# A change to a kernel

A Trainium2 kernel in raw Bass. Each change is traced through the code before it is run; then its result is given, and at the end why.

## The inputs

From the reference program:

~~~python
D_MODEL = 1024
BATCH = 1
SEQ = 512
DEPTH = 1
MEM_TOKENS = 256
N_MEM_HEADS = 4
DH_MEM = 128
MEM_WIDTH = N_MEM_HEADS * DH_MEM
N_DIFF_HEADS = 8
DH_DIFF = 64
DIFF_Q_WIDTH = N_DIFF_HEADS * 2 * DH_DIFF
DIFF_V_WIDTH = N_DIFF_HEADS * 2 * DH_DIFF
Q_BLOCK = 128
POOL_WINDOWS = (2, 4, 8, 16)
POOL_GROUPS = len(POOL_WINDOWS)
POOL_GROUP_WIDTH = 128
POOL_WIDTH = POOL_GROUPS * POOL_GROUP_WIDTH
N_BRANCHES = 3
IN_COLS = 2 * DIFF_Q_WIDTH + DIFF_V_WIDTH + POOL_WIDTH + MEM_WIDTH + N_BRANCHES * D_MODEL
D_FF = 2816
CONV_WIDTH = 3
NORM_EPS = 1e-6
DEPTH_2 = 2
GRID_W = 64
CTX_LEN = 256
HEAD_DIM = 64
ROPE_THETA = 10000.0
EPS = 1e-6
NEG_INF = -1e30
ATTN_SCALE = HEAD_DIM ** -0.5
A_HEADS = 8
A_KV_HEADS = 2
B_HEADS = 8
B_KV_HEADS = 2
B_WINDOW = 128
C_WIDTH = 512
C_CONV = 31
D_HEADS = 8
NA_KH = 8
NA_KW = 16
A_Q = A_HEADS * HEAD_DIM
A_KV = A_KV_HEADS * HEAD_DIM
B_Q = B_HEADS * HEAD_DIM
B_KV = B_KV_HEADS * HEAD_DIM
D_W = D_HEADS * HEAD_DIM
EVEN_IN = sum(EVEN_WIDTHS)
def setup_inputs(seed=0):
    out = dict(first_inputs(seed))
    for name, value in second_inputs(seed + 1).items():
        if name != "x":
            out[name + "_2"] = value
    return out
def setup_inputs(seed=0):
    import zlib
    import numpy as np
    out = dict(_drawn_inputs(seed))
    spreads = {}
    factors = {'lambda_k1': 3.181,
     'lambda_q2': 3.335,
     'norm_mem': 8.0,
     'conv_b': 3.311,
     'ctx_2': 5.928,
     'mod_b_2': 8.0,
     'norm_g_2': 8.0,
     'a_q_gain_2': 8.0,
     'a_k_gain_2': 8.0,
     'b_sink_2': 8.0,
     'c_dw_b_2': 42.828,
     'c_ln_g_2': 22.424,
     'c_ln_b_2': 57.481,
     'd_rpb_2': 8.0}
    for name, (base, spread) in spreads.items():
        noise = np.random.default_rng([zlib.crc32(name.encode()), seed]).standard_normal(out[name].shape)
        drawn = base * np.exp(spread * noise) if base else spread * noise
        out[name] = __import__('jax').numpy.asarray(drawn.astype(out[name].dtype))
    for name, factor in factors.items():
        out[name] = (out[name] * factor).astype(out[name].dtype)
    return out
~~~

## The kernel

This version passes the check below. Parts that the changes do not touch are left out, as marked.

~~~python
import math
from contextlib import contextmanager
import numpy as np
import concourse.bass as bass
from concourse import mybir
from concourse.alu_op_type import AluOpType as ALU
F32 = mybir.dt.float32
F32R = mybir.dt.float32r
ACT = mybir.ActivationFunctionType
AX = mybir.AxisListType.X
P = 128
EPS = 1e-6
D_MODEL, SEQ, MEM, CTX = 1024, 512, 256, 256
# ... lines 14 to 16 left out
ALL = CTX + SEQ
# ... lines 18 to 23 left out
HEAD = 64
# ... lines 25 to 41 left out
def near_columns():
# ... lines 43 to 48 left out
    rows_ = r_k - r
    used = np.concatenate([none == 0, none > 0, none == 0], 1)
    return (np.concatenate([outer_q, none, inner_q], 1), np.concatenate([outer_k, none, inner_k], 1),
            np.concatenate([rows_, none, rows_], 1), used)
def shape_tables():
    f = np.float32
    t = {}
    t["ident"] = np.eye(P, dtype=f)
# ... lines 57 to 65 left out
    half = HEAD // 2
    freqs = 10000.0 ** (-np.arange(0, half, 2, dtype=f) / half)
    ang = np.concatenate([(tok // GRID_W).astype(f)[:, None] * freqs, (tok % GRID_W).astype(f)[:, None] * freqs], -1)
    pair = (np.arange(P) % HEAD) // 2
# ... lines 70 to 79 left out
    same = np.arange(P)[:, None] // HEAD == np.arange(P)[None, :] // HEAD
    t["head_block"] = (same / HEAD).astype(f)
    t["head_gather"] = np.ascontiguousarray(t["head_block"][:, ::HEAD])
# ... lines 83 to 96 left out
    def by(self, *event):
        event = event if len(event) > 1 else event[0]
        assert self.n < len(self.events) and self.events[self.n] == event, (self.name, event, self.events[self.n:self.n + 2])
        self.n += 1
        return self.sem, 1
ONE = lambda n: [1] * n
GATED_POOL = [1, 1, 2] * 4
JOBS = [("up_", ONE(4)), ("q", ONE(8)), ("k", ONE(8)), ("v", [0, 4] * 4), ("pg", GATED_POOL), ("qm", ONE(4)), ("km", ONE(4)),
# ... lines 105 to 107 left out
        ("u0", ONE(4)), ("u1", ONE(4)), ("dq", ONE(4)), ("dk", ONE(4)), ("dv", [0, 6] * 2), ("dg", ONE(4)), ("cg", ONE(4)),
        ("wo3", ONE(8))]
BY_ACT = dict(up_="-A-A", q="A" * 8, k="A" * 8, v="A" * 16, pg="AA--" * 4, qm="-A-A", km="-A-A", vm="-A-A", agt="AA--" * 4,
              mg="AA--" * 4, wo="A" * 8, dn="A" * 8, qA="AAAA", qB="AAAA", u0="--AA", u1="--AA", dq="AAAA", dk="AAAA",
              dv="A" * 12)
BY_DVE = dict(up_="D-D-", qm="D-D-", km="D-D-", vm="D-D-", qB="DDDD", wo2="D" * 8, u0="DD--", u1="DD--", cg="DDDD", wo3="D" * 8)
# ... lines 114 to 120 left out
def build(nc, a):
    PE, ACTE, DVE, POOL, SP = nc.tensor, nc.scalar, nc.vector, nc.gpsimd, nc.sync
# ... lines 123 to 137 left out
    ident = sb("ident", [P, P])
# ... lines 139 to 143 left out
    inv_wide = nc.alloc_sbuf_tensor_at("inv_wide", [P, 2, P], F32, offset=base[0])
# ... lines 145 to 159 left out
    ps = nc.alloc_psum_tensor("ps", [P, 8 * 512], F32)
    def bank(b, n=512, off=0, parts=P):
        return ps[0:parts, b * 512 + off:b * 512 + off + n]
# ... lines 163 to 225 left out
    mprobsT = [put(f"probsT{n}", [P, MEM]) for n in range(2)]
# ... lines 227 to 243 left out
    for x_ in "AB":
# ... lines 245 to 321 left out
    def signal(name, events):
        signals.append(Signal(nc, name, events))
        return signals[-1]
    first_chunk, n_chunks, chunk_last, round_after, n_tiles = {}, 0, [], {}, {}
    for job, ends in JOBS:
        first_chunk[job], u = n_chunks, 0
        for c, n in enumerate(ends):
# ... lines 329 to 334 left out
            else:
                chunk_last.append((job, u + n - 1))
                if not (job == "qA" and c >= 3 or job == "up" and (c < 3 or c == 43) or (job, c) in (("u0", 3), ("wo2", 7))):
                    round_after[job, u] = n_chunks + c + 3 + (job in ("qA", "up", "wo2", "u0", "cg", "wo3"))
# ... lines 339 to 410 left out
    exped = signal("exped", units)
    turned = signal("turned", units)
    inverted = signal("inverted", units)
    copied_dve = signal("copied_dve", units)
    copied_act = signal("copied_act", units)
    weighted = signal("weighted", units)
# ... lines 417 to 434 stand in the diff
    ts_hi = signal("ts_hi", ts_events)
    ts_lo = signal("ts_lo", ts_events)
    windows = signal("windows", range(4))
    pooled = signal("pooled", range(4))
    pool_hi = signal("pool_hi", range(4))
    pool_lo = signal("pool_lo", range(4))
# ... lines 441 to 503 left out
    def in_ring(name, tiles, emptied, banks=(0, 1, 2, 3)):
        for u in range(tiles):
# ... lines 506 to 537 left out
    for name, n in (("u0", 4), ("u1", 4), ("dq", 4), ("dk", 4), ("dv", 12), ("cg", 4), ("wo3", 8)):
# ... lines 539 to 561 left out
    D = D_MODEL
# ... lines 563 to 565 left out
    SOURCES = dict(
# ... lines 567 to 580 left out
        u0=at_cols(od, 0, 256) + at_cols(od, 512, 768), u1=at_cols(od, 256, 512) + at_cols(od, 768, 1024),
# ... lines 582 to 603 left out
    def act_round(c):
# ... lines 605 to 610 left out
        ACTE.activation(whi[:, p, 0:n], raw[:, p, 0:n], ACT.Copy).then_inc(*chunk_hi.by(c))
# ... lines 612 to 684 left out
    def mm3(out, whi_, wlo_, xhi_, xlo_, first, last, flip=False):
        for n, (w, x) in enumerate(((wlo_, xhi_), (whi_, xlo_), (whi_, xhi_))):
            l, r = (x, w) if flip else (w, x)
            ins = PE.matmul(out, l, r, start=first and n == 0, stop=last and n == 2)
# ... lines 689 to 692 left out
    def pe_tile(job, u, xs, hi, lo, kt, ready=None, order=None):
        b = ring_bank(job, u)
        wait_bank(job, u)
        for n, (xh, xl, tok_) in enumerate(xs):
            for i, k in enumerate(order or range(kt)):
                if ready:
                    ready(n, k)
                ins = mm3(bank(b + (1 if job == "vB" else 4) * n, tok_), hi[:, k], lo[:, k], xh[:, k, 0:tok_], xl[:, k, 0:tok_],
# ... lines 701 to 707 left out
    def pe_gemm(job, xs, ready=None, after_tile=None, first=0, order=None, tiles=None):
        for u in range(first, tiles or len(SOURCES[job])):
            c = first_chunk[job] + u
            PE.wait_ge(*chunk_lo(c))
            hi, lo = chunk_views(c)
            for _ in pe_tile(job, u, xs, hi, lo, DT, ready if u == 0 else None, order):
# ... lines 714 to 716 left out
    def pe_gated_branch(job, bx, kt, before_branch, ready):
        for j in range(4):
            c = first_chunk[job] + len(SOURCES[job]) // 4 * j
            for i in range(2):
                PE.wait_ge(*chunk_lo(c + i))
                hi, lo = chunk_views(c + i)
                for _ in pe_tile(job, 4 * j + i, X, hi, lo, DT):
# ... lines 724 to 726 left out
            for i in range(2):
                n = c + 2 + (i if kt == DT else 0)
                PE.wait_ge(*chunk_lo(n))
                hi, lo = [w[:, :, (i * P if kt < DT else 0):(i * P if kt < DT else 0) + P] for w in chunk_views(n)]
                for _ in pe_tile(job, 4 * j + 2 + i, bx, hi, lo, kt, ready if j == i == 0 else None):
                    yield
    def pe_gemm_tokens(job, lhs, after_pair=None):
        for p in range(len(SOURCES[job]) // 2):
            c = first_chunk[job] + 2 * p
            PE.wait_ge(*chunk_lo(c + 1))
            hi, lo = pair_views(c)
            for n, (xh, xl, blk) in enumerate(lhs):
# ... lines 739 to 742 left out
                for k in range(DT):
                    ins = mm3(out, hi[:, k], lo[:, k], xh[:, k, ts], xl[:, k, ts], k == 0, k == DT - 1, flip=True)
# ... lines 745 to 775 left out
    def act_copy(job, u, dst, src, scale=1.0):
        ACTE.wait_ge(*tile_done(job, u))
        ACTE.activation(dst, src, ACT.Copy, scale=scale).then_inc(*freed_act.by(job, u))
# ... lines 779 to 820 left out
    def pe_ctx_back(t):
        b, at = ctx_back_bank(t)
        for k in range(CB):
            ins = PE.transpose(bank(b, P, at + k * P), cin2[:, k, t * P:(t + 1) * P], ident[:])
        ins.then_inc(*fm_turned.by("c", t))
    def act_ctx_back(t):
        b, at = ctx_back_bank(t)
        ACTE.wait_ge(*fm_turned("c", t // 2 * 2 + 1))
        ACTE.activation(cT[:, t, :], bank(b, CTX, at), ACT.Copy).then_inc(*fm_act.by("c", t))
    def pe_token_to_split(name, block, n, first):
        for t in range(n):
            PE.wait_ge(*first(t))
            wait_bank(name, t)
            for k in range(NB):
                ins = PE.transpose(bank(ring_bank(name, t), P, k * P), block(t, k), ident[:])
            ins.then_inc(*ts_turned.by(name, t))
    def act_token_to_split(name, hi, n, gain=None):
        for t in range(n):
            ACTE.wait_ge(*ts_turned(name, t))
            if gain is None:
                ACTE.activation(hi[:, t, :], bank(ring_bank(name, t)), ACT.Copy).then_inc(*ts_hi.by(name, t))
# ... lines 842 to 844 left out
    def dve_token_to_split(name, hi, lo, n, gain=None):
        for t in range(n):
            DVE.wait_ge(*ts_hi(name, t))
            if gain is None:
                DVE.tensor_tensor(lo[:, t, :], bank(ring_bank(name, t)), f(hi[:, t, :]),
                                  ALU.subtract).then_inc(*ts_lo.by(name, t))
            else:
                DVE.scalar_tensor_tensor(lo[:, t, :], bank(ring_bank(name, t)), gain, f(hi[:, t, :]),
# ... lines 853 to 859 left out
    def pe_sum_squares(name, between={}):
        for t in range(DT):
# ... lines 862 to 864 left out
            for b in range(NB):
                ins = PE.matmul(bank(7, 1, b), wsq[name][t % 2][:, b * P:(b + 1) * P], ones[:, 0:1],
                                start=t == 0 and b == 0, stop=t == DT - 1, skip_group_check=True)
# ... lines 868 to 883 left out
    def pe_sum_of_sum(name, sum_, last):
        PE.wait_ge(*last)
        nb = tokens(name) // P
        for b in range(nb):
            ins = PE.matmul(bank(sum_bank(name), 1, b), sum_[:, b * P:(b + 1) * P], ones[:, 0:1], start=b == 0, stop=True,
                            skip_group_check=True)
        ins.then_inc(*sqsum.by(name, DT - 1))
    def pe_sum_and_last(name, of, waits):
        for n, (rows, wait) in enumerate(zip((acc[of], asq[of][(DT - 1) % 2]), waits)):
            PE.wait_ge(*wait)
            for b in range(NB):
                ins = PE.matmul(bank(7, 1, b), rows[:, b * P:(b + 1) * P], ones[:, 0:1], start=n == b == 0, stop=n == 1,
                                skip_group_check=True)
# ... lines 897 to 910 left out
    def pe_spread(name, b):
        PE.wait_ge(*rstd(name))
        nb = tokens(name) // P
        for k in range(nb):
            ins = PE.matmul(bank(b, P, k * P), statistics(name)[1][:, k:k + 1].to_broadcast([P, P]), ident[:])
# ... lines 916 to 922 left out
    def act_apply(name, hi, shift_of=None, beside=lambda t: None):
        n = tokens(name)
        to, of = orders(name)
        for t in range(DT):
            beside(t)
            ACTE.wait_ge(*n_scaled(name, t))
            if shift_of is None:
                ACTE.activation(hi[:, t, 0:n], wtmp[name][t % 3][:], ACT.Copy).then_inc(*n_hi.by(name, t))
# ... lines 931 to 933 left out
    def dve_apply(name, src, hi, lo, b, gain_of, shift_of=None):
        n = tokens(name)
        to, of = orders(name)
        def low(t):
            DVE.wait_ge(*n_hi(name, t))
            h = f(hi[:, t, 0:n])
            if shift_of is None:
                DVE.tensor_tensor(lo[:, t, 0:n], wtmp[name][t % 3][:], h, ALU.subtract).then_inc(*n_lo.by(name, t))
# ... lines 942 to 980 left out
    def sp_start():
        for b in range(NB):
            SP.dma_start(xin[:, b, :], a["x"][0][b * P:(b + 1) * P, :]).then_inc(x_landed[b], 16)
            if b == 0:
                SP.dma_start(ident[:], a["t_ident"]).then_inc(ident_landed, 16)
# ... lines 986 to 1034 left out
    def dve_diag_of_rows(name, b, dst):
# ... lines 1036 to 1039 left out
        DVE.tensor_scalar(dst, ident[:], rstd_[:, b:b + 1], None, ALU.mult).then_inc(*diag.by(name, b))
# ... lines 1041 to 1070 left out
    def pe_columns():
# ... lines 1072 to 1074 left out
        for g in range(n_groups):
            PE.transpose(bank(4 + g, P), rows[:, g, :], ident[:]).then_inc(*cols_turned.by(g))
# ... lines 1077 to 1080 left out
    def act_columns():
        for g in range(n_groups):
            ACTE.wait_ge(*cols_turned(g))
            ACTE.activation(cols[:, g * P:(g + 1) * P], bank(4 + g, P), ACT.Copy).then_inc(*cols_set.by(g))
# ... lines 1085 to 1160 left out
    def pe_attention(x_, us, probs, probsT, before=lambda s: None):
        n = len(us)
        for s in range(n + 4):
# ... lines 1164 to 1174 left out
            if s < n:
# ... lines 1176 to 1179 left out
                for off, w, q_, k_ in u["scores"]:
                    ins = PE.matmul(ps[:, b * 512 + off:b * 512 + off + w], q_, k_, start=True, stop="added" not in u,
                                    skip_group_check="added" in u)
                for off, w, q_, k_ in u.get("added", ()):
                    ins = PE.matmul(ps[:, b * 512 + off:b * 512 + off + w], q_, k_, start=False, stop=True,
                                    skip_group_check=True)
# ... lines 1186 to 1202 left out
    def dve_attention(x_, us, probsT, scale=1.0, before=lambda s: None):
        n = len(us)
        for s in range(n + 4):
# ... lines 1206 to 1235 left out
            if 0 <= s - 2 < n:
                t, u = s - 2, us[s - 2]
                half = (u["n"] // P + 1) // 2 * P
# ... lines 1239 to 1249 left out
                DVE.tensor_copy(probsT[t % 2][:, 0:half], bank(4, half)).then_inc(*copied_dve.by(x_, t))
            yield
    def act_attention(x_, us, probs, probsT, scale=1.0, before=lambda s: None):
        n = len(us)
        for s in range(n + 4):
# ... lines 1255 to 1269 left out
            if 0 <= s - 2 < n:
                t, w = s - 2, us[s - 2]["n"]
                half = (w // P + 1) // 2 * P
# ... lines 1273 to 1275 left out
                ACTE.activation(probsT[t % 2][:, half:w], bank(5, w - half), ACT.Copy).then_inc(*copied_act.by(x_, t))
# ... lines 1277 to 1360 left out
    def act_diff():
        for s in range(N_D + 7):
# ... lines 1363 to 1370 left out
            if 0 <= s - 3 < N_D:
# ... lines 1372 to 1375 left out
                ACTE.activation(aT[u % 2][:, 0:n], bank(6, n), ACT.Copy).then_inc(*d_copied.by(u))
# ... lines 1377 to 1419 left out
    def act_gated_branch(job, after=lambda u: None, before_branch=lambda: None):
# ... lines 1421 to 1434 left out
    def dve_gated_branch(job, after=lambda u: None, before_branch=lambda: None):
# ... lines 1436 to 1554 left out
    def act_branches():
        ACTE.wait_ge(*d_squared(N_D - 1))
        ACTE.activation(hrms, hs, ACT.Sqrt, scale=1.0 / P, bias=eps).then_inc(*head_rms.by(0))
# ... lines 1558 to 1562 left out
        def split(u):
            if u % 4 >= 2:
# ... lines 1565 to 1568 left out
                ACTE.activation(ahi[:, t, :], mixT[:, t, :], ACT.Copy, scale=0.5).then_inc(*mx_hi.by(t))
# ... lines 1570 to 1605 left out
    def act_mix():
        def evict(u):
            b = bank(ring_bank("wo", u))
            ACTE.wait_ge(*tile_done("wo", u))
            if u == DT - 1:
                ACTE.wait_ge(*summed("mix", u - 2))
                ACTE.activation(asq["mix"][u % 2][:], b, ACT.Square).then_inc(*last_square.by("mix"))
                ACTE.activation(yT[:, u, :], b, ACT.Copy).then_inc(*freed_act.by("wo", u))
# ... lines 1614 to 1637 left out
        ACTE.activation(up_scale[:], bank(5), ACT.Copy).then_inc(*scale_set.by(0))
# ... lines 1639 to 1663 left out
    def pe_up_first():
        views = [chunk_views(first_chunk["up"] + u) for u in range(UP_FIRST)]
        for k in range(DT):
# ... lines 1667 to 1669 left out
            for u, (hi, lo) in enumerate(views):
# ... lines 1671 to 1673 left out
                ins = mm3(bank(ring_bank("up", u)), hi[:, k], lo[:, k], hhi[:, k, :], hlo[:, k, :], k == 0, k == DT - 1)
# ... lines 1675 to 1678 left out
    def pe_ffn():
# ... lines 1680 to 1685 left out
        for c in range(24):
            u, kk = divmod(c, 3)
            PE.wait_ge(*chunk_lo(first_chunk["dn"] + c))
            hi, lo = chunk_views(first_chunk["dn"] + c)
            if kk == 0:
                wait_bank("dn", u)
            for k in range(min(8, FT - 8 * kk)):
# ... lines 1693 to 1695 left out
                ins = mm3(bank(ring_bank("dn", u)), hi[:, k, :], lo[:, k, :], fhi[:, kf, :], flo[:, kf, :], kf == 0,
# ... lines 1697 to 1710 left out
    def pe_c_turn(t):
# ... lines 1712 to 1715 left out
        for k in range(CB):
            ins = PE.transpose(bank(6 + t % 2, P, k * P), cin[:, k, t * P:(t + 1) * P], ident[:])
        ins.then_inc(*c_turned.by(t))
    def pe_qa_ctx(u):
        c = first_chunk["qA"] + u
        PE.wait_ge(*chunk_lo(c))
        hi, lo = chunk_views(c)
# ... lines 1723 to 1726 left out
        for k in range(DT):
            if u == 0:
                PE.wait_ge(*c_lo(k))
            ins = mm3(bank(4 + u % 2, CTX), hi[:, k, :], lo[:, k, :], chi[:, k, :], clo[:, k, :], k == 0, k == DT - 1)
# ... lines 1731 to 1733 left out
    def act_ffn():
# ... lines 1735 to 1747 left out
        def finish(n):
# ... lines 1749 to 1755 left out
            else:
                ACTE.wait_ge(*ffn_prod(j))
                ACTE.activation(fhi[:, j, :], w, ACT.Copy).then_inc(*ffn_hi.by(j))
# ... lines 1759 to 1763 left out
        def evict_down(c):
# ... lines 1765 to 1775 left out
            if u == DT - 1:
                ACTE.wait_ge(*summed("down", u - 2))
                ACTE.activation(asq["down"][u % 2][:], b, ACT.Square).then_inc(*last_square.by("down"))
                ACTE.activation(ydn[:, u, :], b, ACT.Copy).then_inc(*freed_act.by("dn", u))
                return
            ACTE.activation(ydn[:, u, :], b, ACT.Copy)
# ... lines 1782 to 1789 left out
    def act_c_rms():
        rms_, _ = statistics("c0")
        ACTE.wait_ge(ctx_landed, 16)
        for b in range(CB):
            act_step(ACTE.activation(ps[:, 6 * 512:8 * 512], cin[:, b, :], ACT.Square, accum_out=hs[:, 16 + b:17 + b]))
# ... lines 1795 to 1804 left out
    def act_c(t):
# ... lines 1806 to 1814 left out
        ACTE.activation(chi[:, t, :], c_work(t), ACT.Copy).then_inc(*c_hi.by(t))
# ... lines 1816 to 1902 left out
    def pe_turn_values(x_, b):
        PE.wait_ge(*kv_taken(x_, 1))
        for k in range(ALL // P):
            ins = PE.transpose(bank(b + k // 4, P, k % 4 * P), vT_[x_][:, k * P:(k + 1) * P], ident[:])
        ins.then_inc(*v_turned.by(x_))
    def act_keys_values(x_, u):
# ... lines 1909 to 1913 left out
        ACTE.activation(dst[:, CTX:], bank(b), ACT.Copy)
        ACTE.activation(dst[:, 0:CTX], bank(7 if job == "vB" else 4 + b, CTX), ACT.Copy).then_inc(*kv_taken.by(x_, u))
        act_round(first_chunk[job] + 3)
    def act_values(x_, b):
        ACTE.wait_ge(*v_turned(x_))
        for n in range(2):
            first, last = 4 * n, min(4 * n + 4, ALL // P)
            ins = ACTE.activation(v3[x_][:, first:last, :], bank(b + n, (last - first) * P).rearrange("p (k n) -> p k n", n=P),
                                  ACT.Copy)
        ins.then_inc(*v_taken.by(x_))
    def pe_even_projections():
        at = pe_qa_ctx(3)
        views = [chunk_views(first_chunk["qA"] + u) for u in range(4)]
        for t in range(DT):
            PE.wait_ge(*squared("hx0", t))
            for b in range(NB):
                ins = PE.matmul(bank(7, 1, b), wsq["hx0"][t % 2][:, b * P:(b + 1) * P], ones[:, 0:1],
                                start=t == 0 and b == 0, stop=t == DT - 1, skip_group_check=True)
# ... lines 1932 to 1948 left out
        def qa_step(u, k):
            hi, lo = views[u]
            ins = mm3(bank(ring_bank("qA", u)), hi[:, k, :], lo[:, k, :], hhi[:, k, :], hlo[:, k, :], k == 0, k == DT - 1)
# ... lines 1952 to 2019 left out
    def act_even_projections():
        def take_ctx(u):
            ACTE.wait_ge(*qa_ctx(u))
            ACTE.activation(qT3["A"][:, u, 0:CTX], bank(4 + u % 2, CTX), ACT.Copy).then_inc(*qa_ctx_taken.by(u))
# ... lines 2024 to 2032 left out
        def evict_a(u):
# ... lines 2034 to 2037 left out
            ACTE.activation(qT3["A"][:, u, CTX:], bank(ring_bank("qA", u)), ACT.Copy).then_inc(*freed_act.by("qA", u))
# ... lines 2039 to 2049 left out
        ACTE.activation(qinv, bank(6, 48), ACT.Sqrt, bias=eps, scale=1.0).then_inc(*qk_rms.by("queries"))
# ... lines 2051 to 2054 left out
        ACTE.activation(k_rms[:], ps[:, 6 * 512:6 * 512 + ALL], ACT.Sqrt, bias=eps, scale=1.0).then_inc(*qk_rms.by("keys"))
# ... lines 2056 to 2058 left out
        at = act_take("qB", lambda u: act_copy("qB", u, qT3["B"][:, u, CTX:], bank(ring_bank("qB", u)), HEAD ** -0.5))
# ... lines 2060 to 2064 left out
    def act_cross_keys(x_):
        ACTE.wait_ge(*roped(x_, 4))
        ACTE.activation(kx_[x_][HEAD:2 * HEAD, :], kk_[x_][0:HEAD, :], ACT.Copy)
        ACTE.activation(kx_[x_][0:HEAD, :], kk_[x_][HEAD:2 * HEAD, :], ACT.Copy).then_inc(*keys_crossed.by(x_))
# ... lines 2069 to 2075 left out
    def dve_even_projections():
# ... lines 2077 to 2092 left out
        at = dve_take("qB", lambda u: dve_copy("qB", u, qT3["B"][:, u, 0:CTX], bank(4 + ring_bank("qB", u), CTX),
                                               HEAD ** -0.5))
# ... lines 2095 to 2105 left out
    def turned_to(probsT, p, s, u, half):
        first, off = min(u["tiles"]), p % 2 * P + half * HEAD
        return probsT[s][p // 2 % 2][:, first:first + len(u["tiles"]), off:off + HEAD]
    def turned_from(u, half):
        n = len(u["tiles"])
        return bank(4 + half, n * HEAD).rearrange("p (k n) -> p k n", n=HEAD)
    def halves_turned(half):
        rows_ = slice(half * HEAD, (half + 1) * HEAD)
        return rows_, ident[rows_, rows_]
    def pe_scores(x_, p, u):
        for off, w, at in u["scores"]:
            for s in range(2):
                first = u["at"][s] + off
                if off == 512 and s == 0:
                    PE.wait_ge(*p_scored(x_, p, "own bank"))
                ins = PE.matmul(ps[:, first:first + w], u["q"][s], u["k"][s][:, at:at + w])
                if off == 0 and s == 1 and (x_, p) in wide:
                    ins.then_inc(*p_scored.by(x_, p, "own bank"))
        ins.then_inc(*p_scored.by(x_, p))
    def pe_turn(x_, p, u, s, probs, last):
        PE.wait_ge(*p_exped(x_, p, s))
        if last:
            PE.wait_ge(*p_copied_dve(x_, *last))
            PE.wait_ge(*p_copied_act(x_, *last))
        first = min(u["tiles"])
        for n, k in enumerate(u["tiles"]):
# ... lines 2132 to 2155 stand in the diff
        for p in range(n + 3):
            if p < n:
                before(p)
                if p:
                    PE.wait_ge(*p_maxed(x_, p - 1, 1))
                pe_scores(x_, p, us[p])
            if 1 <= p <= n:
                pe_turn(x_, p - 1, us[p - 1], 0, probs, last)
            if p >= 3 and p % 2 and p < n + 2:
                pe_values(x_, (p - 3) // 2, us, probsT)
            beside(p)
# ... lines 2167 to 2184 stand in the diff
            if p < n:
                u = us[p]
                neg_max, total, _, esink = pair_stats(p)
                before(p)
                for s in range(2):
                    if s and p:
                        copy(p - 1, 1)
                    ACTE.wait_ge(*p_maxed(x_, p, s))
                    if p >= 4:
                        ACTE.wait_ge(*p_inverted(x_, p - 4))
                    S = probs[s][p % 2][:, 0:u["n"]]
                    ins = ACTE.activation(S, S, ACT.Exp, bias=neg_max[:, s:s + 1], scale=-1.0, accum_out=total[:, s:s + 1])
# ... lines 2197 to 2203 stand in the diff
        at, n = u["at"][s], u["n"]
        DVE.wait_ge(*p_scored(x_, p))
        if p >= 2:
            DVE.wait_ge(*p_turned(x_, p - 2, s))
        if p >= 4:
            DVE.wait_ge(*p_exped(x_, p - 4, s))
        DVE.tensor_tensor_reduce(probs[s][p % 2][:, 0:n], ps[:, at:at + n], u["bias"][s], u["scale"][s],
                                 u["nsink"][s] if "nsink" in u else LARGE, ALU.add, ALU.min,
                                 pair_stats(p)[0][:, s:s + 1]).then_inc(*p_maxed.by(x_, p, s))
    def dve_pairs(x_, us, probs, probsT, before=lambda p: None, beside=lambda p: None):
# ... lines 2214 to 2219 stand in the diff
                            turned_from(us[p], 0)).then_inc(*p_copied_dve.by(x_, p, s))
        for p in range(n + 4):
            if p >= 4 and p % 2 == 0 and p < n + 3:
                dve_out((p - 4) // 2, x_, us)
            if 3 <= p <= n + 1 and p % 2:
                dve_widen((p - 3) // 2, x_)
            if p < n:
                before(p)
                dve_maximum(x_, p, us[p], 0, probs)
            if 1 <= p <= n:
                copy(p - 1, 0)
                u = us[p - 1]
                _, total, inv, esink = pair_stats(p - 1)
                DVE.wait_ge(*p_exped(x_, p - 1, 1))
                if "sink" in u:
                    dve_step(DVE.tensor_tensor(total, total, esink, ALU.add))
                    dve_after()
                DVE.reciprocal(inv, total).then_inc(*p_inverted.by(x_, p - 1))
# ... lines 2238 to 2260 stand in the diff
        for n in range(4):
            kv = n // 2
            heads_ = (2 * n, 2 * n + 1)
            own = kk_[x_], kx_[x_]
            base = dict(k=[(own[0] if s == kv else own[1])[s * HEAD:(s + 1) * HEAD, :] for s in range(2)],
                        v=lambda k, s, kv=kv: v3[x_][:, KEY_BLOCK[k], kv * HEAD:(kv + 1) * HEAD])
            if x_ == "B":
                base.update(sink=[sink[:, h:h + 1] for h in heads_], nsink=[nsink[:, h:h + 1] for h in heads_])
            def pair(i, at, key_blocks, scores, zero):
                tiles = len(key_blocks)
                u = dict(base, n=tiles * P, at=(0, ALL), scores=scores, tiles=[KEY_BLOCK.index(k) for k in key_blocks],
                         q=[qT3[x_][s * HEAD:(s + 1) * HEAD, n, at:at + P] for s in range(2)],
                         scale=[qinv[:, at // P * 8 + h:at // P * 8 + h + 1] if x_ == "A" else -1.0 for h in heads_],
                         out=qT3[x_][:, n, at:at + 2 * P] if i % 2 == 0 else None)
                u["bias"] = [band[:, zero * P:(zero + tiles) * P] if x_ == "B" else zero1.to_broadcast([P, tiles * P])] * 2
# ... lines 2276 to 2292 left out
    def pe_even_pairs():
# ... lines 2294 to 2309 left out
        return pe_pairs("E", even_units, probs2, probsT2, before, beside)
    GATED = [("ag", u) for u in range(4)] + [("bg", u) for u in range(4)]
    def pe_even_gates():
        for i, (job, u) in enumerate(GATED):
            c = first_chunk[job] + u
            PE.wait_ge(*chunk_lo(c))
            hi, lo = chunk_views(c)
            PE.wait_ge(*(g_silu(*GATED[i - 1]) if i else v_taken("B")))
            for k in range(DT):
                mm3(bank(6), hi[:, k, :], lo[:, k, :], hhi[:, k, :], hlo[:, k, :], k == 0, k == DT - 1)
# ... lines 2320 to 2322 left out
            for k in range(DT):
                ins = mm3(bank(7, CTX), hi[:, k, :], lo[:, k, :], chi[:, k, :], clo[:, k, :], k == 0, k == DT - 1)
# ... lines 2325 to 2337 left out
        S = silu_t[i % 2]
# ... lines 2339 to 2343 left out
    def pool_gate_even(i):
        POOL.wait_ge(*g_silu(*GATED[i]))
        POOL.wait_ge(*p_attended("E", 3 * i + 2))
# ... lines 2347 to 2350 left out
    def act_gated_high(i):
        ACTE.wait_ge(*g_prod(*GATED[i]))
        ACTE.activation(ghi[:, i, :], attended_tile(i), ACT.Copy).then_inc(*g_hi.by(*GATED[i]))
# ... lines 2354 to 2356 left out
    def act_even_attention():
        def beside(p):
# ... lines 2359 to 2363 left out
            if p >= 31 and (p - 31) % 6 == 0 and (p - 31) // 6 < EARLY:
                if p == 31:
                    ACTE.wait_ge(*p_attended("E", 11))
                act_gated_high((p - 31) // 6)
        pairs_ = act_pairs("E", even_units, probs2, probsT2, beside=beside)
# ... lines 2369 to 2375 left out
    def dve_even_attention():
# ... lines 2377 to 2385 left out
        run(dve_pairs("E", even_units, probs2, probsT2, before, beside))
# ... lines 2387 to 2398 left out
    def dve_residual(job, name, layer, ctx):
        def evict(u):
            b = ring_bank(job, u)
            halves = (job, u) == ("wo2", DT - 1)
            DVE.wait_ge(*(last_x("product") if halves else tile_done(job, u)))
# ... lines 2404 to 2407 left out
            if halves:
# ... lines 2409 to 2426 left out
    LATE_WEIGHED, LATE_PRODUCT = {0: 0, 1: 2, 2: 4, 3: 6}, {1: 0, 3: 1, 5: 2, 7: 3}
    def late_product(u):
        if u in LATE_PRODUCT:
            pe_product(1, MOD_LATE + LATE_PRODUCT[u])
    WO2_FIRST = 3
    def pe_even_out():
        first = first_chunk["wo2"]
        views = [chunk_views(first + u) for u in range(WO2_FIRST)]
        for k in range(DT):
            PE.wait_ge(*g_lo(*GATED[k]))
            for u, (hi, lo) in enumerate(views):
                b = ring_bank("wo2", u)
                if k == 0:
                    PE.wait_ge(*chunk_lo(first + u))
                    wait_bank("wo2", u)
                    if b + 4 == 6:
                        PE.wait_ge(*g_silu("bg", 3))
                mm3(bank(b), hi[:, k], lo[:, k], ghi[:, k, CTX:], glo[:, k, CTX:], k == 0, k == DT - 1)
                ins = mm3(bank(b + 4, CTX), hi[:, k], lo[:, k], ghi[:, k, 0:CTX], glo[:, k, 0:CTX], k == 0, k == DT - 1)
# ... lines 2446 to 2448 left out
        run(pe_gemm("wo2", [(Tail(ghi, CTX), Tail(glo, CTX), SEQ), (Tail(ghi, 0), Tail(glo, 0), CTX)],
                    after_tile=late_product, first=WO2_FIRST, tiles=DT - 1))
        c, b = first + DT - 1, ring_bank("wo2", DT - 1)
        PE.wait_ge(*chunk_lo(c))
        hi, lo = chunk_views(c)
        wait_bank("wo2", DT - 1)
        for k in range(DT):
            ins = mm3(bank(b), hi[:, k], lo[:, k], ghi[:, k, CTX:], glo[:, k, CTX:], k == 0, k == DT - 1)
        ins.then_inc(*last_x.by("product"))
        late_product(DT - 1)
        for k in range(DT):
            ins = mm3(bank(b + 4, CTX), hi[:, k], lo[:, k], ghi[:, k, 0:CTX], glo[:, k, 0:CTX], k == 0, k == DT - 1)
        ins.then_inc(*tile_done.by("wo2", DT - 1))
    def act_even_out():
        ACTE.wait_ge(*p_attended("E", 23))
# ... lines 2464 to 2484 left out
    def pe_odd_projections():
        PE.wait_ge(*mod_set(1, MOD_CHUNKS - 2))
        PE.wait_ge(*summed("layer", DT - 2))
        for b in range(NB):
            PE.matmul(bank(7, 1, b), acc["layer"][:, b * P:(b + 1) * P], ones[:, 0:1], start=b == 0, stop=False,
                      skip_group_check=True)
        PE.wait_ge(*squared("layer", DT - 1))
        for b in range(NB):
            ins = PE.matmul(bank(7, 1, b), asq["layer"][(DT - 1) % 2][:, b * P:(b + 1) * P], ones[:, 0:1], start=False,
                            stop=True, skip_group_check=True)
        ins.then_inc(*sqsum.by("hx1", DT - 1))
        views = [chunk_views(first_chunk["u0"] + u) for u in range(U0_FIRST)]
        for u in range(U0_FIRST):
            PE.wait_ge(*chunk_lo(first_chunk["u0"] + u))
            wait_bank("u0", u)
# ... lines 2500 to 2503 left out
        def u0_step(u, k):
            hi, lo = views[u]
            ins = mm3(bank(ring_bank("u0", u)), hi[:, k], lo[:, k], hhi[:, k, :], hlo[:, k, :], k == 0, k == DT - 1)
            if k == DT - 1:
                ins.then_inc(*tile_done.by("u0", u))
# ... lines 2509 to 2516 left out
        run(pe_gemm("u0", X, first=U0_FIRST))
# ... lines 2518 to 2536 left out
        pairs_ = pe_pairs("D", odd_units, probs3, probsT3, pe_keys_there, beside)
# ... lines 2538 to 2565 left out
    def act_odd_projections():
# ... lines 2567 to 2572 left out
        act_round(first_chunk["u0"] + 3)
# ... lines 2574 to 2581 left out
        def evict_dq(u):
            ACTE.wait_ge(*tile_done("dq", u))
            for queries, at in outer_last(dqT[:, u, :]):
                ins = ACTE.activation(queries, bank(ring_bank("dq", u))[:, at], ACT.Copy, scale=HEAD ** -0.5)
            ins.then_inc(*freed_act.by("dq", u))
        run(act_take("dq", evict_dq))
        def evict_dk(u):
            b = ring_bank("dk", u)
            ACTE.wait_ge(*tile_done("dk", u))
            ACTE.activation(dkT[:, u, CTX:], bank(b), ACT.Copy)
            ACTE.activation(dkT[:, u, 0:CTX], bank(4 + b, CTX), ACT.Copy).then_inc(*freed_act.by("dk", u))
# ... lines 2593 to 2628 left out
    def odd_pair(n, i):
# ... lines 2630 to 2634 left out
        return dict(scores=at, n=4 * P, at=(0, 1024), scale=(-1.0, -1.0), tiles=[order.index(k) for k in key_blocks],
                    q=[dqT[s * HEAD:(s + 1) * HEAD, n, i * P:(i + 1) * P] for s in range(2)],
                    k=[dkT[s * HEAD:(s + 1) * HEAD, n, :] for s in range(2)],
                    v=lambda k, s: dvt[:, order[k], (2 * n + s) * HEAD:(2 * n + s + 1) * HEAD],
# ... lines 2639 to 2643 left out
    def act_odd_attention():
        def before(p):
            if p in (5, 9):
                ACTE.wait_ge(*p_maxed("D", p - 2, 1))
# ... lines 2648 to 2658 left out
        run(act_pairs("D", odd_units, probs3, probsT3, before, beside))
# ... lines 2660 to 2665 left out
    def dve_odd_attention():
# ... lines 2667 to 2675 left out
        run(dve_pairs("D", odd_units, probs3, probsT3, before, beside))
    def pe_odd_gates():
        for u in range(4):
            c = first_chunk["dg"] + u
            PE.wait_ge(*chunk_lo(c))
            hi, lo = chunk_views(c)
            if u >= 2:
                PE.wait_ge(*g_silu("dg", u - 2))
            for k in range(DT):
                ins = mm3(bank(6 + u % 2), hi[:, k, :], lo[:, k, :], hhi[:, k, :], hlo[:, k, :], k == 0, k == DT - 1)
# ... lines 2686 to 2699 left out
    def pe_ln_squares():
        for t in range(CT):
            PE.wait_ge(*ln_squared(t))
            for b in range(NB):
                ins = PE.matmul(bank(STAT_BANK, 1, b), sqc[t][:, b * P:(b + 1) * P], ones[:, 0:1], start=t == 0 and b == 0,
                                stop=t == CT - 1, skip_group_check=True)
        ins.then_inc(*conv_summed.by("squares"))
    def act_ln_mean():
        ACTE.wait_ge(*conv_summed("values"))
        ACTE.activation(mean[:], bank(STAT_BANK), ACT.Copy, scale=1.0 / 512).then_inc(*ln_stat.by("mean"))
# ... lines 2710 to 2721 left out
    def dve_ln_diag():
# ... lines 2723 to 2725 left out
        for b in range(NB):
            ins = DVE.tensor_scalar(sqc[0][:, b * P:(b + 1) * P], ident[:], statistics("ln")[1][:, b:b + 1], None, ALU.mult)
# ... lines 2728 to 2749 left out
    def pool_gate_odd(u):
        POOL.wait_ge(*g_silu("dg", u))
        POOL.wait_ge(*p_attended("D", 2 * u + 1))
# ... lines 2753 to 2755 left out
    def act_odd_high(u):
        ACTE.wait_ge(*g_prod("dg", u))
        for queries, at in outer_last(dqT[:, u, :]):
            ins = ACTE.activation(ohi[:, 4 + u, at], queries, ACT.Copy)
        ins.then_inc(*g_hi.by("dg", u))
    def dve_odd_low(u):
        DVE.wait_ge(*g_hi("dg", u))
        for queries, at in outer_last(dqT[:, u, :]):
            ins = DVE.tensor_tensor(olo[:, 4 + u, at], queries, f(ohi[:, 4 + u, at]), ALU.subtract)
        ins.then_inc(*g_lo_dve.by("dg", u))
    def pe_odd_out():
        cg = pe_gemm("cg", X)
        next(cg)
        next(cg)
        PE.wait_ge(*p_attended("D", 7))
        pe_ln_spread()
        run(cg)
        def ready(n, k):
            PE.wait_ge(*(g_lo("cg", k) if k < 4 else g_lo("dg", k - 4)))
        run(pe_gemm("wo3", [(ohi, olo, SEQ)], after_tile=pe_rows, ready=ready, order=(4, 5, 6, 7, 0, 1, 2, 3)))
    def act_odd_out():
        ACTE.wait_ge(*p_attended("D", 7))
# ... lines 2778 to 2782 left out
        def evict(u):
# ... lines 2784 to 2787 left out
            ACTE.activation(ohi[:, u, :], pg[u % 2][:], ACT.Copy).then_inc(*g_hi.by("cg", u))
# ... lines 2789 to 2814 left out
    def pe_rows(u, last=False):
        t = u if last else u - 1
# ... lines 2817 to 2821 left out
        for k in range(NB):
            ins = PE.transpose(bank(4 + t % 2, P, k * P), xT[:, t, k * P:(k + 1) * P], ident[:])
# ... lines 2824 to 2937 left out
~~~

## The check

Each version is built for the chip and then run in the instruction-level simulator with its race detector on. The run must end, and the outputs must be finite and agree with the reference within bounds. A version can fail by a data race, a semaphore race, a deadlock, NaN or inf, wrong values, a read of memory that it has not written, or a refusal by the build. The simulator fills memory that was never written with NaN and refuses most reads of bytes that still belong to an earlier tile.

## Change 1, to the kernel above

~~~diff
--- before.py
+++ after.py
@@ -417,18 +417,18 @@
     attended = signal("attended", units)
     pairs = [(x_, p) for x_, n in (("E", 48), ("D", 16)) for p in range(n)]
     halves = [(*p, s) for p in pairs for s in range(2)]
+    with_inverse = halves[:96] + [("E", 48, 1)] + halves[96:] + [("D", 16, 1)]
     outs = [(x_, g) for x_, n in (("E", 24), ("D", 8)) for g in range(n)]
     wide = [("E", p) for p in range(48) if p % 6 in ((0, 1, 2, 3) if p < 24 else (1, 2))]
     p_scored = signal("p_scored", [e for pair in pairs for e in ([(*pair, "own bank")] if pair in wide else []) + [pair]])
     p_maxed = signal("p_maxed", halves)
     p_exped = signal("p_exped", halves)
-    p_turned = signal("p_turned", halves)
-    p_copied_dve = signal("p_copied_dve", halves)
-    p_copied_act = signal("p_copied_act", halves)
+    p_turned = signal("p_turned", with_inverse)
+    p_copied_dve = signal("p_copied_dve", with_inverse)
+    p_copied_act = signal("p_copied_act", with_inverse)
     p_inverted = signal("p_inverted", pairs)
     p_weighted = signal("p_weighted", outs)
     p_widened = signal("p_widened", outs)
-    p_inv_copied = signal("p_inv_copied", outs)
     p_attended = signal("p_attended", outs)
     ts_events = each("ao", DT) + each("om", MEM_HEADS)
     ts_turned = signal("ts_turned", ts_events)
@@ -2132,24 +2132,38 @@
             for half in range(2):
                 rows_, own = halves_turned(half)
                 ins = PE.transpose(bank(4 + half, HEAD, (k - first) * HEAD), probs[s][p % 2][rows_, n * P:(n + 1) * P], own)
+        if s and p and p % 2 == 0:
+            ins = pe_turn_inverse(x_, p // 2 - 1)
         ins.then_inc(*p_turned.by(x_, p, s))
+    def pe_turn_inverse(x_, g):
+        PE.wait_ge(*p_widened(x_, g))
+        for half in range(2):
+            rows_, own = halves_turned(half)
+            for n in range(2):
+                ins = PE.transpose(bank(4 + half, HEAD, INV_AT + n * HEAD), inv_wide[rows_, n, :], own)
+        return ins
     V_BANK = 3
+    INV_AT = 6 * HEAD
+    def inverse_to(us, g, half):
+        return us[2 * g]["out"].rearrange("p (n h q) -> p h n q", n=2, h=2)[:, half]
+    def inverse_from(half):
+        return bank(4 + half, P, INV_AT).rearrange("p (n q) -> p n q", n=2)
+    def values_at(g):
+        return V_BANK * 512 + g % 2 * 2 * P
     def pe_values(x_, g, us, probsT):
         u0, u1 = us[2 * g], us[2 * g + 1]
         first, second = set(u0["tiles"]), set(u1["tiles"])
         tiles = sorted(first & second) + sorted(first ^ second)
         PE.wait_ge(*p_copied_dve(x_, 2 * g + 1, 1))
         PE.wait_ge(*p_copied_act(x_, 2 * g + 1, 1))
-        if g:
-            PE.wait_ge(*p_attended(x_, g - 1))
+        if g >= 2:
+            PE.wait_ge(*p_attended(x_, g - 2))
         for n, k in enumerate(tiles):
             lo, hi = 0 if k in first else P, 2 * P if k in second else P
             for s in range(2):
-                PE.matmul(ps[s * HEAD:(s + 1) * HEAD, V_BANK * 512 + lo:V_BANK * 512 + hi], u0["v"](k, s),
-                          probsT[s][g % 2][:, k, lo:hi], start=n == 0, stop=n == len(tiles) - 1, skip_group_check=True)
-        PE.wait_ge(*p_widened(x_, g))
-        for n in range(2):
-            ins = PE.transpose(bank(V_BANK, P, 2 * P + n * P), inv_wide[:, n, :], ident[:])
+                ins = PE.matmul(ps[s * HEAD:(s + 1) * HEAD, values_at(g) + lo:values_at(g) + hi], u0["v"](k, s),
+                                probsT[s][g % 2][:, k, lo:hi], start=n == 0, stop=n == len(tiles) - 1,
+                                skip_group_check=True)
         ins.then_inc(*p_weighted.by(x_, g))
     def pe_pairs(x_, us, probs, probsT, before=lambda p: None, beside=lambda p: None):
         n, last = len(us), None
@@ -2167,18 +2181,23 @@
             if 1 <= p <= n:
                 pe_turn(x_, p - 1, us[p - 1], 1, probs, (p - 1, 0))
                 last = (p - 1, 1)
+            if p == n + 1:
+                pe_turn_inverse(x_, n // 2 - 1).then_inc(*p_turned.by(x_, n, 1))
             yield
     def act_pairs(x_, us, probs, probsT, before=lambda p: None, beside=lambda p: None):
         n = len(us)
         def copy(p, s):
             ACTE.wait_ge(*p_turned(x_, p, s))
+            if s and p and p % 2 == 0:
+                ins = ACTE.activation(inverse_to(us, p // 2 - 1, 1), inverse_from(1), ACT.Copy)
+            if p == n:
+                ins.then_inc(*p_copied_act.by(x_, p, s))
+                return
             if p >= 4:
                 ACTE.wait_ge(*p_weighted(x_, (p - 4) // 2))
             ACTE.activation(turned_to(probsT, p, s, us[p], 1), turned_from(us[p], 1),
                             ACT.Copy).then_inc(*p_copied_act.by(x_, p, s))
         for p in range(n + 4):
-            if p >= 4 and p % 2 == 0 and p < n + 3:
-                act_inverse((p - 4) // 2, x_, us)
             beside(p)
             if 1 <= p <= n:
                 copy(p - 1, 0)
@@ -2197,7 +2216,7 @@
                     if "sink" in u:
                         ins = ACTE.activation(esink[:, s:s + 1], u["sink"][s], ACT.Exp, bias=neg_max[:, s:s + 1])
                     ins.then_inc(*p_exped.by(x_, p, s))
-            if p == n:
+            if p in (n, n + 1):
                 copy(p - 1, 1)
             yield
     def dve_maximum(x_, p, u, s, probs):
@@ -2214,6 +2233,11 @@
         n = len(us)
         def copy(p, s):
             DVE.wait_ge(*p_turned(x_, p, s))
+            if s and p and p % 2 == 0:
+                ins = DVE.tensor_copy(inverse_to(us, p // 2 - 1, 0), inverse_from(0))
+            if p == n:
+                ins.then_inc(*p_copied_dve.by(x_, p, s))
+                return
             if p >= 4:
                 DVE.wait_ge(*p_weighted(x_, (p - 4) // 2))
             DVE.tensor_copy(turned_to(probsT, p, s, us[p], 0),
@@ -2238,23 +2262,23 @@
             if p < n:
                 dve_maximum(x_, p, us[p], 1, probs)
             beside(p)
-            if 1 <= p <= n:
+            if 1 <= p <= n + 1:
                 copy(p - 1, 1)
             yield
     def dve_widen(g, x_):
         DVE.wait_ge(*p_inverted(x_, 2 * g + 1))
         if g:
-            DVE.wait_ge(*p_weighted(x_, g - 1))
+            DVE.wait_ge(*p_turned(x_, 2 * g, 1))
         at = 48 + 16 * (g % 2)
         inv = small[:, at:at + 16].rearrange("p (n e) -> p n e", n=2)[:, :, 4:6]
         DVE.tensor_scalar(inv_wide[:].rearrange("p n (s d) -> p n s d", s=2),
                           inv.unsqueeze(3).to_broadcast([P, 2, 2, HEAD]), 0.5, None, ALU.mult).then_inc(*p_widened.by(x_, g))
     def dve_out(g, x_, us):
-        DVE.wait_ge(*p_inv_copied(x_, g))
-        DVE.tensor_tensor(us[2 * g]["out"], bank(V_BANK, 2 * P), us[2 * g]["out"], ALU.mult).then_inc(*p_attended.by(x_, g))
-    def act_inverse(g, x_, us):
-        ACTE.wait_ge(*p_weighted(x_, g))
-        ACTE.activation(us[2 * g]["out"], bank(V_BANK, 2 * P, 2 * P), ACT.Copy).then_inc(*p_inv_copied.by(x_, g))
+        DVE.wait_ge(*p_weighted(x_, g))
+        DVE.wait_ge(*p_copied_act(x_, 2 * g + 2, 1))
+        DVE.wait_ge(*p_copied_dve(x_, 2 * g + 2, 1))
+        DVE.tensor_tensor(us[2 * g]["out"], ps[:, values_at(g):values_at(g) + 2 * P], us[2 * g]["out"],
+                          ALU.mult).then_inc(*p_attended.by(x_, g))
     KEY_BLOCK = (2, 3, 0, 1, 4, 5)
     def even_pairs(x_):
         us = []
~~~

### Trace

1. The hunks in order.
 - Events: `with_inverse` adds ("E",48,1) and ("D",16,1) to `p_turned`, `p_copied_dve` and `p_copied_act`; `p_inv_copied` goes.
 - `pe_turn`: for s=1 and p even ≥2 it appends four transposes of `inv_wide` into banks 4 and 5, columns 384..511.
 - `pe_values`: output alternates between columns 0..255 and 256..511 of bank 3; the wait becomes `p_attended(g-2)`; the inverse transposes and the `p_widened` wait leave.
 - `pe_pairs`: at p=n+1 a last inverse turn.
 - `act_pairs`, `dve_pairs`: `copy` also takes the inverse into `out`; one extra copy at p=n+1; `act_inverse` is gone.
 - `dve_widen`: waits `p_turned(2g,1)` instead of `p_weighted(g-1)`.
 - `dve_out`: waits `p_weighted(g)` and both copied events of (2g+2,1).

2. Event order. `halves[:96]` is 48 E pairs times 2, so (E,48,1) follows (E,47,1). PE increments (47,0) and (47,1) in iteration 48 and (48,1) in iteration 49. ACT does `copy(47,1)` at p=48 and `copy(48,1)` at p=49 through `if p in (n, n+1)`. DVE's `1 <= p <= n + 1` gives the same. D ends with (15,1), then (16,1). The `by` assertion is met. At p==n `copy` returns before `us[p]` is indexed.

3. Do the new columns fit? Even units have at most six key tiles, so turns fill 6*64 = 384 columns; `INV_AT` is 384 and 2*64 more ends at 512. Odd units have four tiles, ending at 256. No overlap.

4. Are the values placed as before? `inv_wide[rows_, n, :]` is [64,128] and its transpose is [128,64] at 384+n*64 in bank 4+half. `inverse_from` is [P,2,64]. `inverse_to` splits 256 columns as (n h q) and picks h, so column n*128+half*64+q receives the inverse of query half*64+q of pair n. That matches the old layout. The odd `out` expression is in omitted lines; its old use with a 2*P-wide operand fits the same split.

5. Operand rules. Rows 0..63 and 64..127 with the matching identity block are the shape already used for `probs`. The Trainium skill's PSUM page forbids different row tiles in one bank at once; half 0 goes only to bank 4 and half 1 only to bank 5, so the rule is kept. ACT and DVE may read fp32 PSUM and write SBUF. `dve_out` has one PSUM input.

6. First trips for g=0. DVE iteration 2 sets `p_inverted(1)`. DVE iteration 3 starts with `dve_widen(0)`. PE iteration 3 does scores 3, turn(2,0), `pe_values(0)`, then turn(2,1), which waits `p_widened(0)`. DVE iteration 3 later does `copy(2,1)`, and ACT iteration 3 does `copy(2,1)` between its two exps. DVE iteration 4 opens with `dve_out(0)`, whose waits all come from iteration 3. No cycle.

7. Middle trip, g=10. `dve_widen(10)` in DVE iteration 23 waits `p_turned(20,1)`, from PE iteration 21. PE turn(22,1) in iteration 23 waits that widen. `pe_values(10)` waits `p_attended(8)`, from DVE iteration 20. `dve_out(10)` is in iteration 24. ACT at p=31 waits `p_attended("E",11)`: DVE iteration 26 sets it and needs ACT's `copy(24,1)`, from ACT iteration 25. Every edge points backwards.

8. Bank 3: can `pe_values(g)` write while `dve_out(g-1)` reads the other half of the same bank? The explicit wait names only g-2. `pe_values(g)` also waits `p_copied_dve(2g+1,1)`, incremented in DVE iteration 2g+2, and `dve_out(g-1)` stands at the start of that iteration. DVE is strict FIFO on the skill's PSUM page, so the read precedes the copy whose increment PE sees. For g=1, where no attended wait exists, (3,1) comes in iteration 4 after `dve_out(0)`. Ordered.

9. Accumulation flags in bank 3. A `start` for g clears bits of the whole bank in its quadrants, but group g-1 has finished accumulating and its data stay. The two s matmuls write partitions 0..63 and 64..127, separate quadrants.

10. `inv_wide` reuse. The removed wait `p_weighted(g-1)` guarded the old transposes. Their successors end with `p_turned(2g,1)`, which the new wait names. In `small`, `p_inverted(2g+1)` follows the reciprocal of 2g in DVE order.

11. `out` shares bytes with the queries. The inverse is written after `p_turned(2g+2,1)`, behind scores 2g and 2g+1 in PE order, and TensorE matmuls complete in program order. ACT and DVE write disjoint 64-column runs. `dve_out` waits both engines, its own included, so the same-engine read after write is closed too.

12. Banks 4 and 5 in the loop. The inverse copies stand before the increment-carrying probs copies on FIFO queues, and the next `pe_turn` waits for both copied events through `last`. For the final turn at p=n+1, `pe_values(23)` has just waited for (47,1) on both engines; D does so with (15,1).

13. Last trips. DVE 49: `dve_widen(23)`, then `copy(48,1)`. PE 49: values 23, then the turn. ACT 49: `copy(48,1)`. DVE 50: `dve_out(23)`, allowed by 50 < 51. D is the same with 17 and 18.

14. What follows the tail? `pe_even_out` writes `bank(b + 4, CTX)` for its first tiles, presumably banks 4 to 6. Before the change, banks 4 and 5 were drained by the waits inside `pe_values(23)`; now the inverse of g=23 stays there until `copy(48,1)`. `g_lo(*GATED[0])` is early and the `g_silu` wait is only for bank 6. The closing wait would have to be inside `wait_bank("wo2", u)`, whose events are left out. If they name `p_attended("E",23)`, the new copies are covered, since `dve_out(23)` waits on them; if they name only `p_maxed`, a bank conflict follows. The printed lines do not decide it.

15. The odd tail: `pe_odd_out` issues the first `cg` tile with one moving operand, then waits `p_attended("D",7)` before `pe_ln_spread`; the printed later use of banks 4 and 5, `pe_rows`, comes after that. The bank of that tile is in omitted lines.

16. Weighing. No printed line shows a fault; counts, layout, waits and tail trips agree. Within the loop the riskiest new access is PE writing half of bank 3 beside DVE's read, closed by `PE.wait_ge(*p_copied_dve(x_, 2 * g + 1, 1))`. The residual risk is the hand-over of banks 4 and 5 to `wo2`, a possible data race. The forecast is a pass.

Verdict before the run: it passes the check (chance of passing: 70 in 100).

### Result

The version failed with a data race.

~~~text
PsumBankConflict: PSUM bank conflict (core 0): PE WRITE(ps) and the earlier DVE READ(ps) both use PSUM bank 4, partitions 0-31, and nothing orders them: the earlier instruction is DVE instruction #1557 and engine PE is only synchronized with DVE instructions through #1556.
Prior Instruction I-18180 : DVE TensorCopy wait:S[p_turned]>=97 out=[dt.float32@q_B_134_set+2304:[[3072, 128], [128, 2], [1, 64]]] in=[dt.float32@ps_set+2432:[[4096, 128], [1, 128]]]  update:S[p_copied_dve]++1
Current Instruction I-9613 :  PE Matmult out=[dt.float32@ps_set+2048:[[4096, 128], [1, 256]]] in=[dt.float32r@g_hi_lo_164_set:[[12288, 128], [1, 256]], dt.float32r@w_lo_51_set:[[4096, 128], [1, 128]]] start_tensor_calc=True stop_tensor_calc=False tile_size=(128, 128) tile_position=(0, 0) 
~~~

## Trying a fix

Step 14 found this fault. PE I-9613 writes bank 4 (ps+2048) for the first `wo2` tile, while DVE I-18180 (`p_turned`>=97, ps+2432) is the inverse copy (E,48,1), instruction #1557. PE knows only #1556. Bank 5 has the same gap toward ACT; both need waits in `pe_even_out`.

~~~diff
--- before.py
+++ after.py
@@ -2457,4 +2457,6 @@
         first = first_chunk["wo2"]
         views = [chunk_views(first + u) for u in range(WO2_FIRST)]
+        PE.wait_ge(*p_copied_dve("E", 48, 1))
+        PE.wait_ge(*p_copied_act("E", 48, 1))
         for k in range(DT):
             PE.wait_ge(*g_lo(*GATED[k]))
~~~

The waits put both last inverse reads before any `wo2` write to banks 4 and 5. Both copies need only the final turn, which PE most likely issued earlier, so no deadlock is expected. Later increments belong to D and follow turns that PE issues after these waits. The remaining risk is the odd tail: an omitted line could place a write in bank 4 or 5. Chance of passing: 85 in 100.

The patched version passed the check.

The run bears out that no race remains once PE waits for both tail reads; it was not run on a chip. The patch cures the fault and keeps the change. It gives up the overlap of the first product into bank 0 with those reads; waits for `k == 0` just before the `b + 4` product should keep it, but that form was not run. That bank 5 is written there rests on the left-out ring. The ACT wait was not tested alone.

## Why change 1 failed

The Trainium skill's PSUM page decides the case: two engines may not touch one bank and 32-partition quadrant at the same time, even at disjoint columns, so software has to order them. Before the change the last reads of banks 4 and 5 were the pair 47 copies, awaited in `pe_values(23)`. The chip does not arbitrate: an overlap raises `PSUM_COLLISION` and the read mostly returns wrong data, so the outputs on a chip can be wrong.

The trace in hindsight. Step 14 found the exact place and then set it aside: "The printed lines do not decide it." It allowed that `wait_bank("wo2", u)` might carry `p_attended("E",23)` for the upper bank. The printed lines `if b + 4 == 6:` and `PE.wait_ge(*g_silu("bg", 3))` pointed the other way: the upper bank gets a wait of its own there, and only where it is bank 6. The step had itself noted that the waits in `pe_values(23)` used to drain banks 4 and 5. A new last reader with no new wait before the next writer called for a forecast of failure.

Step 15 left the odd tail open as well. The patched version passed with that tail untouched, so the check found no conflict there. Step 16 saw the residual risk at the right place but still forecast a pass.

To carry over. When a change adds a last read of a PSUM bank after a loop, find the next access to that bank by another engine past the loop's end and name a wait that covers the read, either on the read itself or on an event ordered after it. A wait that covers only the previous last read is no longer enough.
